# A change to a kernel

A Trainium2 kernel in Tile. Each change is traced through the code before it is run; then its result is given, and at the end why.

## The inputs

From the reference program:

~~~python
D_MODEL = 1024
BATCH = 1
SEQ = 1024
DEPTH = 1
GRID_W = 64
CTX_LEN = 256
N_MIXERS = 2
N_HY_LAYERS = (DEPTH + N_MIXERS - 1) // N_MIXERS
N_ML_LAYERS = DEPTH // N_MIXERS
EPS = 1e-6
SHORT_W = 3
HY_EMB_BANDS = 16
HY_EMB_DIM = 1 + 2 * HY_EMB_BANDS
HY_FILTER_WIDTH = 64
HY_MAX_DECAY = math.log(1e-2) / 0.3
HY_MIN_DECAY = math.log(1e-2) / 1.5
ML_INNER = 2 * D_MODEL
ML_HEADS = 4
ML_HEAD_DIM = ML_INNER // ML_HEADS
ML_QKV_BLOCK = 4
ML_N_BLOCKS = ML_INNER // ML_QKV_BLOCK
ML_CHUNK = 128
ML_NORM_EPS = 1e-5
FFN_HIDDEN = 2816
kernel_name = 'hyena_mlstm_prefix_dit'
~~~

The reference program's inputs, by name, type and shape:

~~~text
x: float32 [1, 1024, 1024]
c: float32 [1, 1024]
ctx: float32 [1, 256, 1024]
c_ctx: float32 [1024]
mod_w: float32 [1, 1024, 6144]
mod_b: float32 [1, 6144]
norm_g: float32 [1, 2, 1024]
final_g: float32 [1024]
hy_w_in: float32 [1, 1024, 3072]
hy_b_in: float32 [1, 3072]
hy_sc_w: float32 [1, 3, 3072]
hy_sc_b: float32 [1, 3072]
hy_f_w1: float32 [1, 33, 64]
hy_f_b1: float32 [1, 64]
hy_f_w2: float32 [1, 64, 64]
hy_f_b2: float32 [1, 64]
hy_f_w3: float32 [1, 64, 64]
hy_f_b3: float32 [1, 64]
hy_f_wout: float32 [1, 64, 2048]
hy_freq: float32 [1, 64]
hy_bias: float32 [1, 1024]
hy_w_out: float32 [1, 1024, 1024]
hy_b_out: float32 [1, 1024]
ml_w_in: float32 [0, 1024, 4096]
ml_conv_w: float32 [0, 3, 2048]
ml_conv_b: float32 [0, 2048]
ml_wq: float32 [0, 512, 4, 4]
ml_wk: float32 [0, 512, 4, 4]
ml_wv: float32 [0, 512, 4, 4]
ml_w_gate: float32 [0, 6144, 16]
ml_b_gate: float32 [0, 16]
ml_norm_w: float32 [0, 2048]
ml_skip: float32 [0, 2048]
ml_w_down: float32 [0, 2048, 1024]
ffn_w_up: float32 [1, 1024, 5632]
ffn_conv_w: float32 [1, 3, 3, 2816]
ffn_conv_b: float32 [1, 2816]
ffn_w_down: float32 [1, 2816, 1024]
~~~

## The kernel

This version passes the check below. Parts that the changes do not touch are left out, as marked.

~~~python
import math
from contextlib import ExitStack
import numpy as np
import concourse.bass as bass
import concourse.tile as tile
from concourse import mybir
from concourse._compat import with_exitstack
F32 = mybir.dt.float32
F32R = mybir.dt.float32r
AF = mybir.ActivationFunctionType
ALU = mybir.AluOpType
PSUM = bass.MemoryType.PSUM
DRAM = bass.MemoryType.DRAM
L = 1024
D = 1024
NF = 2048
FH = 2816
NHT = FH // 128
# ... lines 19 to 39 left out
class Kern:
    def __init__(self, ctx, tc, a):
        self.ctx, self.tc, self.nc, self.a = ctx, tc, tc.nc, a
    def pool(self, name, **kw):
        return self.ctx.enter_context(self.tc.tile_pool(name=name, **kw))
    def mm3(self, out, lh, ll, rh, rl, start, stop, **kw):
        mm = self.nc.tensor.matmul
        mm(out=out, lhsT=lh, rhs=rh, start=start, stop=False, **kw)
        mm(out=out, lhsT=lh, rhs=rl, start=False, stop=False, **kw)
        mm(out=out, lhsT=ll, rhs=rh, start=False, stop=stop, **kw)
    def split(self, hi, lo, src):
        self.nc.scalar.activation(out=hi, in_=src, func=AF.Copy)
        self.nc.vector.tensor_tensor(out=lo, in0=src, in1=hi.bitcast(F32), op=ALU.subtract)
    def bank(self, tag, name):
        pool = self.ps if tag == "mm" else self.pa
        return pool.tile([128, 512], F32, tag=tag, name=name, bufs=4)
    def run(self):
        nc, a, tc = self.nc, self.a, self.tc
        self.cp = self.pool("cp", bufs=1)
        self.wp = self.pool("wp", bufs=2)
        self.hp = self.pool("hp", bufs=1)
        self.xp = self.pool("xp", bufs=1)
        self.ps = self.pool("ps", bufs=4, space=PSUM)
        self.pas = self.ctx.enter_context(ExitStack())
        self.pa = self.pas.enter_context(self.tc.tile_pool(name="pa", bufs=4, space=PSUM))
        self.dr = self.pool("dr", bufs=1, space=DRAM)
        self.consts()
        self.wplan()
        with ExitStack() as s1:
            self.fp = s1.enter_context(tc.tile_pool(name="fp", bufs=2))
            s2 = s1.enter_context(ExitStack())
            self.sp = s2.enter_context(tc.tile_pool(name="sp", bufs=1))
            self.filter_loads()
            self.more_consts()
            self.first_loads()
            self.filter_mlp()
            self.mods_start(1, DV1)
            self.first_pre(0)
            self.mods_start(0, DV0)
            self.wsplit(1)
            self.hT, self.q = {}, {}
            with tc.high_priority():
                self.first_norm(0)
            self.wsplit(2)
            self.first_pre(1)
# ... lines 85 to 91 stand in the diff
            self.main = self.main_gen()
            self.weave(s1, s2)
            self.qsplit(0, 4, 8)
            for cp in range(2, 4):
                self.opmm(0, 0, cp)
                self.qsplit(1, 4 * cp - 8, 4 * cp - 4)
        self.fp = None
        self.op = self.pool("op", bufs=1)
        self.outproj()
        with ExitStack() as s:
            self.pas.close()
            self.pc = s.enter_context(tc.tile_pool(name="pc", bufs=2, space=PSUM))
# ... lines 104 to 106 left out
    def xtile(self, i, shape, name):
        return self.xp.tile(shape, F32, tag=f"x{i}", name=name)
    def weave(self, s1, s2):
        def switch():
            s2.close()
            self.np_ = s1.enter_context(self.tc.tile_pool(name="np", bufs=1))
# ... lines 113 to 125 left out
        for i, (name, t0, tm, t1) in enumerate(PLAN):
            n = make[name][0]
            for k in range(n):
                f = 2 * (k + 1) / n
                ev.append((t0 + (tm - t0) * f if f < 1 else tm + (t1 - tm) * (f - 1), i, k, name))
        ev.sort()
        gens, m = {}, 0
        for t, _, k, name in ev:
            while m < 26 and m < t - 1e-9:
                next(self.main)
                m += 1
            if name not in gens:
                gens[name] = make[name][1]()
            next(gens[name])
        for _ in self.main:
            pass
        for g in gens.values():
# ... lines 143 to 149 stand in the diff
        nc.scalar.activation(out=self.scl, in_=self.cvec, func=AF.Silu)
        self.mshift = {ch: cp.tile([128, KT], F32, name=f"mod{ch}") for ch in (0, 1, 3, 4)}
        self.invn = cp.tile([128, KT], F32, name="invn")
        dr = self.dr
        self.dk = dr.tile([16, 128, D], F32, name="dk")
        self.kd = dr.tile([16, 128, D], F32, name="kd")
        self.dz = [dr.tile([16, 128, 512], F32, name=f"dz{h}") for h in range(2)]
        self.dd = [dr.tile([16, 128, 512], F32, name=f"dd{h}") for h in range(2)]
        self.du = dr.tile([NHT, 128, L], F32, name="du")
        self.dx = dr.tile([8, 128, D], F32, name="dx")
        self.dg = [dr.tile([128, D], F32, name=f"dg{i}") for i in range(2)]
    def vec(self, name, shape, eng):
        t = self.cp.tile(shape, F32, name="v_" + name)
        eng.dma_start(out=t, in_=self.a[name])
        return t
    def more_consts(self):
        nc, a, cp = self.nc, self.a, self.cp
# ... lines 167 to 172 left out
        self.cw = self.vec("ffn_conv_w", [128, NHT, 9], nc.gpsimd)
        self.cb = self.vec("ffn_conv_b", [128, NHT], nc.gpsimd)
    def htile(self, k, th, hl, name, dt=F32R):
        return self.hp.tile([128, 512], dt, tag=f"h{hl}{k}_{th}", name=name)
    def ftile(self, tag, name, dt=F32, bufs=3):
        if tag in ("h", "l"):
            bufs = 4
        return self.fp.tile([128, 512], dt, tag=tag, name=name, bufs=bufs)
    def rp(self, name):
        return self.fp.tile([128, D], F32, tag="rp", name=name, bufs=4)
    def filter_loads(self):
        nc, a, sp = self.nc, self.a, self.sp
        fw = self.fp.tile([128, 512], F32, tag="az", name="fw", bufs=1)
        nc.vector.memset(fw, 0.0)
# ... lines 187 to 193 stand in the diff
            nc.scalar.dma_start(out=self.fv[64 * h:64 * h + 64], in_=a["f_vec"])
        for i, n in ((1, "hy_f_w2"), (2, "hy_f_w3")):
            for h in range(2):
                pr = slice(64 * h, 64 * h + 64)
                nc.gpsimd.dma_start(out=self.fw[i][pr, pr], in_=a[n])
    def filter_late(self):
        nc, a, sp = self.nc, self.a, self.sp
        self.woh = sp.tile([128, D], F32R, name="woh")
        self.wol = sp.tile([128, D], F32R, name="wol")
        self.split(self.woh, self.wol, self.wo)
        self.delta = sp.tile([128, D], F32, tag="delta", name="delta")
        nc.sync.dma_start(out=self.delta, in_=a["k_delta"].broadcast_to([128, D]))
        self.tneg = sp.tile([128, 16], F32, name="tneg")
# ... lines 207 to 211 left out
    def filter_mlp(self):
        nc, a, sp = self.nc, self.a, self.sp
        fv = self.fv
        self.s_h = sp.tile([128, 16, 128], F32R, name="s_h")
        self.s_l = sp.tile([128, 16, 128], F32R, name="s_l")
        zero = sp.tile([64, 1024], F32, tag="kacc", name="zero")
# ... lines 218 to 222 left out
        fb = self.cp.tile([128, 3], F32, name="fb")
        nc.vector.tensor_scalar(out=fb, in0=fv[:, 0:3], scalar1=fv[:, 3:4], scalar2=None, op0=ALU.mult)
        cur = [self.pos[hf][0:66] for hf in range(2)]
        for ly, w in enumerate(self.fw):
            for hf in range(2):
                p = self.bank("ax", f"mlp{hf}{ly}")
# ... lines 229 to 240 left out
        for hf in range(2):
            hv = cur[hf].rearrange("p (n i s) -> p n i s", n=8, i=16)
            for g in range(2):
                pr = slice(64 * g, 64 * g + 64)
                o = 64 * g + 32 * hf
                dh = self.s_h[pr, :, o:o + 32].rearrange("p i (n s) -> p n i s", n=8)
# ... lines 247 to 249 left out
    def mod_gen(self, ch, tags):
        nc, a = self.nc, self.a
        acc = self.rp(f"macc{ch}") if self.fp else self.op.tile([128, D], F32, tag="bc0", name=f"macc{ch}")
        for kt in range(KT):
# ... lines 254 to 290 left out
    def mods_start(self, ch, dv):
        nc = self.nc
        ps = [self.bank("mm", f"ms{ch}{h}") for h in range(2)]
        acc = [self.ftile("hl"[h], f"msa{ch}{h}") for h in range(2)]
# ... lines 295 to 298 left out
        for kt in range(KT):
# ... lines 300 to 312 left out
        for h in range(2):
            for j in range(4):
                js = slice(j * 128, j * 128 + 128)
                nc.tensor.matmul(out=p[:, h * 4 + j:h * 4 + j + 1], lhsT=acc[h][:, js], rhs=self.ones[:, 0:1], start=True, stop=True)
        self.mod_fin(ch, p)
    def rstd(self, ss, n, name):
        nc, cp = self.nc, self.cp
        v = cp.tile([128, n], F32, tag="rs_v", name=name + "v", bufs=2)
        nc.vector.tensor_scalar(out=v, in0=ss, scalar1=1.0 / D, scalar2=EPS, op0=ALU.mult, op1=ALU.add)
        r = cp.tile([128, n], F32, tag="rs_r", name=name + "r", bufs=2)
        nc.scalar.activation(out=r, in_=v, func=AF.Sqrt)
        nc.vector.reciprocal(out=r, in_=r)
        t = cp.tile([128, n], F32, tag="rs_t", name=name + "t", bufs=2)
        nc.vector.tensor_tensor(out=t, in0=r, in1=r, op=ALU.mult)
        nc.vector.tensor_tensor(out=t, in0=t, in1=v, op=ALU.mult)
        nc.vector.tensor_scalar(out=t, in0=t, scalar1=-0.5, scalar2=1.5, op0=ALU.mult, op1=ALU.add)
        nc.vector.tensor_tensor(out=r, in0=r, in1=t, op=ALU.mult)
        return r
    def norm_pre(self, xs, junk, name, mid=None):
        nc, cp = self.nc, self.cp
        ss = cp.tile([128, len(xs)], F32, tag="ss", name=name + "ss", bufs=2)
        for j, (x, _) in enumerate(xs):
# ... lines 335 to 338 left out
        for j, (x, xn) in enumerate(xs):
# ... lines 340 to 343 left out
    def norm_T(self, xs, g, sh, dst, tmpf, name):
        nc = self.nc
        for kt in range(KT):
# ... lines 347 to 354 left out
            hl = dst(kt)
            if hl:
                self.split(*hl, t)
    def first_loads(self):
# ... lines 359 to 365 left out
        for step in ORDER:
# ... lines 367 to 371 left out
            else:
                _, ch, k0, k1 = step
                for kt in range(k0, k1):
                    for h in range(2):
                        w = self.htile(n // 4, n % 4 // 2, "hl"[n % 2], f"mw{ch}_{kt}{h}", F32)
# ... lines 377 to 385 left out
    def first_norm(self, th):
        nc, a = self.nc, self.a
        xt = self.xin[th * 4:th * 4 + 4]
        def dst(kt):
# ... lines 390 to 405 left out
    def kern_gen(self, hf):
# ... lines 407 to 409 left out
        acc = self.kacc
        def s0(it, d):
# ... lines 412 to 417 left out
        def s1(it, d):
# ... lines 419 to 428 left out
            if i == 0:
# ... lines 430 to 435 left out
                pc = self.bank("ax", f"pc{hf}")
# ... lines 437 to 449 left out
        def s3(it, d):
            i, hf = it
            o = self.ftile("o", f"ko{i}{hf}")
            nc.scalar.activation(out=o, in_=d["p2"], func=AF.Copy)
            nc.sync.dma_start(out=self.dk[:, i * 8:i * 8 + 8, hf * 512:hf * 512 + 512], in_=o)
        yield from self.pipe(list(zip(OFF["k"], (s0, s1, s2, m2, s3))), [(i, hf) for i in range(15, -1, -1)])
# ... lines 456 to 459 left out
    def kspec_gen(self, hf):
        nc = self.nc
        cs = slice(hf * 512, hf * 512 + 512)
        pair = {}
        def ld(k2, d):
            if k2 % 2 == 0:
                pair[k2] = pair[k2 + 1] = r = self.rp(f"kr{k2}{hf}").rearrange("p (k c) -> p k c", k=2)
                nc.sync.dma_start(out=r, in_=self.dk[k2:k2 + 2, :, cs].rearrange("k p c -> p k c"))
        def lb(k2, d):
            d["bm"] = self.bmat("k_b", k2)
        def s1(k2, d):
            h = self.ftile("h", f"krh{k2}{hf}", F32R)
            l = self.ftile("l", f"krl{k2}{hf}", F32R)
            self.split(h, l, pair[k2][:, k2 % 2])
            d["hl"] = h, l
        def m1(k2, d):
            d["p"] = p = self.bank("ax", f"ks{k2}{hf}")
            self.mm3(p, *d["bm"], *d["hl"], True, True)
        def s2(k2, d):
            o = self.ftile("o", f"kso{k2}{hf}")
            nc.scalar.activation(out=o, in_=d["p"], func=AF.Copy)
            nc.sync.dma_start(out=self.kd[k2, :, cs], in_=o)
        yield from self.pipe(list(zip(OFF["s"], (ld, lb, s1, m1, s2))), range(16))
    def wplan(self):
        a = self.a
        seq = []
        for ct in range(8):
            seq += [(f"in{8 + ct}", a["hy_w_in"][8 + ct], None), (f"in{16 + ct}", a["hy_w_in"][16 + ct], None)]
# ... lines 488 to 494 stand in the diff
            name, src, cp = self.wseq[len(self.wraw)]
            raw = self.wp.tile([128, D], F32, tag="raw", name="wr" + name, bufs=2)
            nc.sync.dma_start(out=raw if cp is None else raw.rearrange("p (a b) -> p a b", a=2), in_=src)
            self.wraw.append(raw)
    def wsplit(self, n):
        nc = self.nc
        while len(self.wspl) < min(n, len(self.wseq)):
            i = len(self.wspl)
# ... lines 503 to 515 stand in the diff
                self.split(h, l, raw)
            else:
                for b in range(2):
                    bs = slice(b * 512, b * 512 + 512)
                    sc = self.invn[:, 2 * cp + b:2 * cp + b + 1]
                    nc.scalar.activation(out=h[:, bs], in_=raw[:, bs], func=AF.Copy, scale=sc)
                    nc.vector.scalar_tensor_tensor(out=l[:, bs], in0=raw[:, bs], scalar=sc, in1=h[:, bs].bitcast(F32), op0=ALU.mult, op1=ALU.subtract)
            self.wspl.append((h, l))
    def wnext(self, name):
        i = self.wi
        self.wi += 1
        assert self.wseq[i][0] == name, (self.wseq[i][0], name)
        self.wsplit(i + 1)
        self.wload(i + 3)
        self.wsplit(i + 2)
        return self.wspl[i]
    def proj(self, name, tags=("mm", "mm")):
        return self.projs([name], tags)[0]
    def projs(self, names, tags=("mm", "mm")):
        w = [self.wnext(n) for n in names]
        ps = [[self.bank(tags[h], f"{n}p{h}") for h in range(2)] for n in names]
        for h in range(2):
            for kt in range(KT):
                ks = slice(kt * 128, kt * 128 + 128)
                rh, rl = self.hT[kt, h]
                for p, (wh, wl) in zip(ps, w):
                    self.mm3(p[h], wh[:, ks], wl[:, ks], rh, rl, kt == 0, kt == KT - 1)
        return ps
    def inproj(self, ct, out, ps=None):
        nc = self.nc
        ps = ps or self.proj(f"in{ct}")
        pad = self.pads[self.npad % 2]
        self.npad += 1
        for h in range(2):
            nc.scalar.activation(out=pad[:, 1 + h * 512:513 + h * 512], in_=ps[h], func=AF.Identity, bias=self.b_in[:, ct:ct + 1])
# ... lines 551 to 555 left out
    def main_gen(self):
# ... lines 557 to 559 left out
        for ct in range(8):
            ps = self.projs([f"in{8 + ct}", f"in{16 + ct}"]) if ct == 0 else (None, None)
            x1 = self.xtile(2, [128, L], f"x1_{ct}")
# ... lines 563 to 582 left out
        for cp in range(2):
# ... lines 584 to 586 left out
    def zfft_a(self, hf):
# ... lines 588 to 590 left out
        def s0(q, d):
# ... lines 592 to 594 left out
        def s1(q, d):
# ... lines 596 to 613 left out
    def zfft_b(self, hf):
# ... lines 615 to 646 left out
        def s1(k2, d):
# ... lines 648 to 679 left out
    def gate_gen(self, hf):
# ... lines 681 to 685 left out
        def s0(ip, d):
# ... lines 687 to 689 left out
        def s1(ip, d):
# ... lines 691 to 721 left out
    def qsplit(self, th, c0, c1):
        nc, q = self.nc, self.q
        ts = slice(th * 512, th * 512 + 512)
        for ct in range(c0, c1):
# ... lines 726 to 730 left out
            self.split(h, l, x)
            q[ct, th] = (h, l)
    def opmm(self, th, dh, cp):
        if cp == 0:
            self.ops = [self.bank("mm" if dh == 0 else "ax", f"op{th}{dh}{j}") for j in range(4)]
        wh, wl = self.wnext(f"o{th}{dh}{cp}")
        for b in range(2):
            ct = 2 * cp + b
            bs = slice(b * 512, b * 512 + 512)
            qh, ql = self.q[ct, th]
            for j in range(4):
                js = slice(j * 128, j * 128 + 128)
                self.mm3(self.ops[j], qh[:, js], ql[:, js], wh[:, bs], wl[:, bs], ct == 0, ct == KT - 1)
    def outproj(self):
# ... lines 745 to 749 left out
        nc.vector.tensor_tensor(out=g1b, in0=g1b, in1=g1, op=ALU.mult)
        self.x1 = [self.xtile(t, [128, D], f"x1o_{t}") for t in range(8)]
        for th in range(2):
            x1 = self.x1[th * 4:th * 4 + 4]
            def load(j):
                t = th * 4 + j
                nc.sync.dma_start(out=x1[j], in_=a["x"][t * 128:t * 128 + 128])
                nc.vector.tensor_tensor(out=x1[j], in0=x1[j], in1=g1b, op=ALU.add)
            def evac(j, dh):
                ds = slice(dh * 512, dh * 512 + 512)
                t = op.tile([128, 512], F32, tag="ot", name=f"ot{th}{dh}{j}", bufs=2)
                nc.vector.tensor_tensor(out=t, in0=ps[j], in1=g1[:, ds], op=ALU.mult)
                nc.vector.tensor_tensor(out=x1[j][:, ds], in0=x1[j][:, ds], in1=t, op=ALU.add)
            if th:
                for cp in range(4):
                    self.opmm(th, 0, cp)
# ... lines 766 to 771 stand in the diff
                evac(cp, 0)
            ps = self.ops
            for j in range(4):
                evac(j, 1)
            for j in range(4):
                nc.sync.dma_start(out=self.dx[th * 4 + j], in_=x1[j])
            xn = [op.tile([128, D], F32, tag=f"xn{j}", name=f"xn{th}{j}") for j in range(4)]
            xs = [(x1[j], xn[j]) for j in range(4)]
            self.norm_pre(xs, lambda: op.tile([128, D], F32, tag="junk", name="junk2"), f"n2{th}")
            if th == 0:
                self.braw = [self.xtile(j, [128, 2, 512], f"braw{j}") for j in range(4)]
                self.B = {}
# ... lines 784 to 789 stand in the diff
        return self.braw[kt % 4][:, kt // 4]
    def braw1(self, name):
# ... lines 792 to 798 stand in the diff
        self.B[("11", "21")[kt // 4], kt % 4] = (h, l)
        return h, l
# ... lines 801 to 820 stand in the diff
            return
        raws = []
        for n, i in (("g", NHT + b), ("a", b)):
            r = self.wp.tile([128, D], F32, tag="raw", name=f"wru{n}{b}", bufs=2)
# ... lines 825 to 830 stand in the diff
            return
        self.up_load(b)
        g, a = self.upraw.pop(b)
        lo, hi = slice(0, 512), slice(512, 1024)
        A = {}
        def hl(which, h, l, src, eng):
            nc.scalar.activation(out=h, in_=src, func=AF.Copy)
            eng.tensor_tensor(out=l, in0=src, in1=h.bitcast(F32), op=ALU.subtract)
            for i, w in enumerate(which):
                A[w] = h[:, i * 512:i * 512 + 512], l[:, i * 512:i * 512 + 512]
# ... lines 841 to 847 stand in the diff
        tt(out=s12[:, hi], in0=s12[:, lo], in1=g[:, lo], op=ALU.subtract)
        tt(out=s43[:, hi], in0=g[:, lo], in1=a[:, lo], op=ALU.subtract)
        tt(out=s43[:, lo], in0=g[:, hi], in1=s12[:, hi], op=ALU.subtract)
        h, l = (op.tile([128, D], F32R, tag=f"xn{i}", name=f"s12{x}{b}") for i, x in enumerate("hl"))
        hl(("S1", "S2"), h, l, s12, nc.vector)
        h, l = (op.tile([128, D], F32R, tag=f"xn{2 + i}", name=f"s43{x}{b}") for i, x in enumerate("hl"))
        hl(("S4", "S3"), h, l, s43, nc.gpsimd)
# ... lines 855 to 1015 stand in the diff
def _r12(x):
    m, e = np.frexp(x)
    return np.ldexp(np.rint(m * 4096.0) / 4096.0, e)
def _hilo(x):
    hi = _r12(x)
    lo = _r12(x - hi)
    return hi.astype(np.float32), lo.astype(np.float32)
def _constants():
    p = np.arange(128)
    n2, n1s = p // 4, p % 4
    A = np.zeros((128, 128))
    for k2 in range(16):
        for s in range(8):
            m, ri = s // 2, s % 2
            ang = 2 * np.pi * ((n2 * k2) % 32) / 32
            if k2 == 0:
                col = np.ones(128) if ri == 0 else (-1.0) ** n2
            else:
                col = np.cos(ang) if ri == 0 else -np.sin(ang)
            A[:, k2 * 8 + s] = col * (n1s == m)
    Az = np.concatenate([A[0:64], A[0:64]])
    n1 = np.arange(64)
    k1 = np.arange(64)
    B = np.zeros((16, 128, 128))
    Bi = np.zeros((16, 128, 128))
    for k2 in range(1, 16):
        th = 2 * np.pi * ((n1[:, None] * (k2 + 32 * k1)[None, :]) % NF) / NF
        c, s = np.cos(th), np.sin(th)
        B[k2, 0::2, :64] = c
        B[k2, 1::2, :64] = s
        B[k2, 0::2, 64:] = -s
        B[k2, 1::2, 64:] = c
        Bi[k2, :64, 0::2] = c.T
        Bi[k2, 64:, 0::2] = -s.T
# ... lines 1050 to 1053 left out
    th = 2 * np.pi * ((n1[:, None] * k[None, :]) % NF) / NF
# ... lines 1055 to 1087 left out
    time = 4 * i[None, :] + n1s[:, None] + 64 * n2[:, None]
# ... lines 1089 to 1094 left out
    bh, bl = _hilo(B)
# ... lines 1096 to 1155 left out
~~~

## The check

Each version is built for the chip and then run in the instruction-level simulator with its race detector on. The run must end, and the outputs must be finite and agree with the reference within bounds. A version can fail by a data race, a semaphore race, a deadlock, NaN or inf, wrong values, a read of memory that it has not written, or a refusal by the build. The simulator fills memory that was never written with NaN and refuses most reads of bytes that still belong to an earlier tile. Tile gives a tile its slot at its first write; tiles of one tag take their slots in the order in which the code first writes them, while other ready work may be reordered; a deadlock over slots is found when the kernel is built.

## Change 1, to the kernel above

~~~diff
--- before.py
+++ after.py
@@ -85,7 +85,7 @@
             self.first_norm(1)
             self.filter_late()
             self.kern0 = self.kern_gen(0)
-            self.pads = [self.xtile(i, [128, L + 2], f"pad{i}") for i in range(2)]
+            self.pads = [self.xtile(i, [128, L + 32], f"pad{i}")[:, 0:L + 2] for i in range(2)]
             for p in self.pads:
                 nc.vector.memset(p[:, 0:1], 0.0)
                 nc.vector.memset(p[:, L + 1:L + 2], 0.0)
@@ -143,7 +143,7 @@
             assert next(g, None) is None
     def consts(self):
         nc, a, cp = self.nc, self.a, self.cp
-        self.ones = cp.tile([128, 128], F32, name="ones")
+        self.ones = cp.tile([128, 136], F32, name="ones")[:, 0:128]
         nc.vector.memset(self.ones, 1.0)
         self.cvec = self.vec("c", [128, KT], nc.sync)
         self.scl = cp.tile([128, KT], F32, name="scl")
@@ -187,7 +187,7 @@
         self.fw = [fw[0:66 if i == 0 else 128, 128 * i:128 * i + 128] for i in range(3)]
         pos = self.rp("pos")
         self.pos = [pos[:, h * 512:h * 512 + 512] for h in range(2)]
-        self.fv = sp.tile([128, 4], F32, name="fv")
+        self.fv = sp.tile([128, 32], F32, name="fv")[:, 0:4]
         for h in range(2):
             nc.sync.dma_start(out=self.pos[h][0:66], in_=a["k_pos"][:, h * 512:h * 512 + 512])
             nc.scalar.dma_start(out=self.fw[0][33 * h:33 * h + 33, 64 * h:64 * h + 64], in_=a["hy_f_w1"])
@@ -488,7 +488,7 @@
         seq += [(f"in{ct}", a["hy_w_in"][ct], None) for ct in range(8)]
         wo = a["hy_w_out"].rearrange("(j a p) d -> j p a d", a=2, p=128)
         seq += [(f"o{th}{dh}{cp}", wo[cp][:, :, dh * 512:dh * 512 + 512], cp) for th in range(2) for dh in range(2) for cp in range(4)]
-        self.wseq, self.wraw, self.wspl, self.wi, self.uspl = seq, [], [], 0, []
+        self.wseq, self.wraw, self.wspl, self.wi = seq, [], [], 0
     def wload(self, n):
         nc = self.nc
         while len(self.wraw) < min(n, len(self.wseq)):
@@ -503,13 +503,6 @@
             self.wload(i + 1)
             name, _, cp = self.wseq[i]
             raw = self.wraw[i]
-            if name in self.late:
-                i = self.late[name]
-                hl = tuple([self.htile(2 * i + b, 0, hl, f"w{hl}{name}{b}") for b in range(2)] for hl in "hl")
-                for b in range(2):
-                    self.split(hl[0][b], hl[1][b], raw[:, b * 512:b * 512 + 512])
-                self.wspl.append(hl)
-                continue
             h = self.wp.tile([128, D], F32R, tag="wh", name="wh" + name, bufs=2)
             l = self.wp.tile([128, D], F32R, tag="wl", name="wl" + name, bufs=2)
             if cp is None:
@@ -766,6 +759,8 @@
                     load(cp)
             ps = self.ops
             for cp in range(4):
+                if th == 1 and cp == 2:
+                    self.up_classic()
                 self.opmm(th, 1, cp)
                 if th == 0:
                     load(cp)
@@ -784,6 +779,8 @@
             else:
                 t = [op.tile([128, 2, 512], F32, tag=f"bc{j}", name=f"b12_{j}") for j in range(2)]
                 self.b12 = [t[j // 2][:, j % 2] for j in range(4)]
+                self.b22s = [op.tile([128, 512], F32, tag=("nt", "ot")[j // 2], name=f"b22_{j}", bufs=2) for j in range(4)]
+                self.tsum = {}
             self.norm_T(xs, self.mshift[4], self.mshift[3], self.b0 if th == 0 else self.b1, self.braw0 if th == 0 else self.braw1, f"n2{th}")
     def braw0(self, name):
         kt = int(name[-1])
@@ -792,7 +789,7 @@
         kt = int(name[-1])
         if kt < 4:
             return self.b12[kt]
-        self.b22 = self.op.tile([128, 512], F32, tag="nt", name=name, bufs=2)
+        self.b22 = self.b22s[kt % 4]
         return self.b22
     def b0(self, kt):
         h, l = (self.op.tile([128, 512], F32R, tag=f"h2{x}{kt}", name=f"b{x}{kt}") for x in "hl")
@@ -801,20 +798,23 @@
     def b1(self, kt):
         nc, j = self.nc, kt % 4
         r, b12 = self.braw[j], self.b12[j]
-        def put(which, out, in0, in1, k, th):
+        def keep(which, src, k, th):
+            h, l = (self.htile(k, th, x, f"t{which}{x}{j}") for x in "hl")
+            self.split(h, l, src)
+            self.B[which, j] = (h, l)
+        def sub(out, in0, in1):
             nc.vector.tensor_tensor(out=out, in0=in0, in1=in1, op=ALU.subtract)
-            h, l = (self.htile(k, th, x, f"t{which}{x}{j}") for x in "hl")
-            self.split(h, l, out)
-            self.B[f"T{which}", j] = (h, l)
         if kt < 4:
-            put(1, r[:, 0], b12, r[:, 0], j, 0)
+            keep("12", b12, 4 + j, 1)
             return None
+        b22 = self.b22
         hl = self.xp.tile([128, 2, 512], F32R, tag=f"x{kt}", name=f"b22hl{j}")
         self.B["22", j] = (hl[:, 0], hl[:, 1])
-        self.split(hl[:, 0], hl[:, 1], self.b22)
-        put(2, r[:, 0], self.b22, r[:, 0], 4 + j, 0)
-        put(3, b12, self.b22, b12, j, 1)
-        put(4, r[:, 1], r[:, 1], r[:, 0], 4 + j, 1)
+        self.split(hl[:, 0], hl[:, 1], b22)
+        self.tsum[1, j] = lambda: (sub(r[:, 0], b12, r[:, 0]), keep("T1", r[:, 0], j, 0))
+        self.tsum[2, j] = lambda: (sub(r[:, 0], b22, r[:, 0]), keep("T2", r[:, 0], j, 1))
+        self.tsum[3, j] = lambda: (sub(b12, b22, b12), keep("T3", b12, 4 + j, 1))
+        self.tsum[4, 3 - j] = lambda: (sub(r[:, 1], r[:, 1], r[:, 0]), keep("T4", r[:, 1], 4 + j, 0))
         return None
     def up_load(self, b):
         if b >= NHT:
@@ -825,6 +825,20 @@
             self.nc.sync.dma_start(out=r, in_=self.a["ffn_w_up"][i])
             raws.append(r)
         self.upraw[b] = raws
+    def up_classic(self):
+        self.upraw, self.A = {}, {}
+        self.up_load(0)
+        g, a = self.upraw.pop(0)
+        gh = self.wp.tile([128, D], F32R, tag="wh", name="gh0", bufs=2)
+        gl = self.wp.tile([128, D], F32R, tag="wl", name="gl0", bufs=2)
+        self.split(gh, gl, g)
+        A = self.A[0] = {}
+        for i in range(2):
+            s = slice(i * 512, i * 512 + 512)
+            h, l = (self.htile(4 + i, 0, x, f"ac{x}{i}") for x in "hl")
+            self.split(h, l, a[:, s])
+            A[f"A1{i + 1}"] = gh[:, s], gl[:, s]
+            A[f"A2{i + 1}"] = h, l
     def up_prep(self, b):
         nc, op = self.nc, self.op
         if b >= NHT:
@@ -841,7 +855,7 @@
         gh = self.wp.tile([128, D], F32R, tag="wh", name=f"gh{b}", bufs=2)
         gl = self.wp.tile([128, D], F32R, tag="wl", name=f"gl{b}", bufs=2)
         hl(("A11", "A12"), gh, gl, g, nc.vector)
-        s12 = self.xtile(2, [128, D], f"s12_{b}")
+        s12 = self.xtile(2, [128, D], f"s12_{b}") if b > 1 else op.tile([128, D], F32, tag="junk", name="s12_1")
         s43 = self.xtile(3, [128, D], f"s43_{b}")
         tt = nc.gpsimd.tensor_tensor
         tt(out=s12[:, lo], in0=a[:, lo], in1=a[:, hi], op=ALU.add)
@@ -855,161 +869,314 @@
         h, l = (op.tile([128, 512], F32R, tag=t, name=f"a22{x}{b}", bufs=2) for t, x in (("ot", "h"), ("nt", "l")))
         hl(("A22",), h, l, a[:, hi], nc.gpsimd)
         self.A[b] = A
-    def up_mm(self, b, out, wa, wb, start, stop):
+    def up_mm(self, b, out, wa, wb, start=False, stop=True):
         ah, al = self.A[b][wa]
         for j in range(4):
             js = slice(j * 128, j * 128 + 128)
             bh, bl = self.B[wb, j]
             self.mm3(out, ah[:, js], al[:, js], bh, bl, start and j == 0, stop and j == 3, skip_group_check=not start)
+    def up_half(self, pad, at, h):
+        nc = self.nc
+        ps = [self.bank("mm", f"uc{r}{h}") for r in range(2)]
+        for r, p in enumerate(ps):
+            for k in range(2):
+                self.up_mm(0, p, f"A{r + 1}{k + 1}", f"{k + 1}{h + 1}", k == 0)
+        nc.scalar.activation(out=pad[:, 1 + 8 * h:9 + 8 * h, 1:65], in_=ps[0].rearrange("p (r c) -> p r c", r=8), func=AF.Copy)
+        nc.scalar.activation(out=at[:, h * 512:h * 512 + 512], in_=ps[1], func=AF.Copy)
+    def up_tail(self, b, pad, at):
+        nc = self.nc
+        acc = self.pc.tile([128, L], F32, tag="acc", name=f"facc{b}", bufs=2)
+        av = acc.rearrange("p (r c) -> p r c", r=16)
+        nc.scalar.activation(out=av, in_=pad[:, 1:17, 1:65], func=AF.Identity, scale=self.cw[:, b, 4:5], bias=self.cb[:, b:b + 1])
+        for i in range(9):
+            if i == 4:
+                continue
+            dy, dx = divmod(i, 3)
+            nc.vector.scalar_tensor_tensor(out=av, in0=pad[:, dy:dy + 16, dx:dx + 64], scalar=self.cw[:, b, i:i + 1], in1=av, op0=ALU.mult, op1=ALU.add)
+        s = self.xtile(0, [128, L], f"fs{b}")
+        nc.scalar.activation(out=s, in_=acc, func=AF.Silu)
+        nc.vector.tensor_tensor(out=s, in0=at, in1=s, op=ALU.mult)
+        nc.sync.dma_start(out=self.du[b], in_=s)
+        self.A.pop(b)
     def ffn_up(self):
         nc, op = self.nc, self.op
-        pads = [op.tile([128, 18, 66], F32, name=f"fpad{i}", tag=f"fpad{i}") for i in range(2)]
-        for p in pads:
+        pads = []
+        for i in range(2):
+            p = op.tile([128, 1216], F32, name=f"fpad{i}", tag=f"fpad{i}")
             nc.gpsimd.memset(p, 0.0)
-        self.upraw, self.A = {}, {}
-        s0, tail = {}, {}
+            pads.append(p[:, 0:18 * 66].rearrange("p (r c) -> p r c", r=18))
+        s0, at, x = {}, {}, {}
         mods = self.mod_gen(5, None)
-        self.up_prep(0)
-        for b in range(NHT + 1):
+        at[0] = op.tile([128, D], F32, tag="macc", name="at0")
+        def p1(b):
+            s0[b] = self.bank("mm", f"s0_{b}")
+            self.up_mm(b, s0[b], "A11", "11", True)
+            x[b] = self.bank("mm", f"ux{b}")
+            nc.scalar.activation(out=x[b], in_=s0[b], func=AF.Copy)
+        def p2(b):
+            self.up_mm(b, x[b], "A12", "21")
+            nc.scalar.activation(out=pads[b % 2][:, 1:9, 1:65], in_=x.pop(b).rearrange("p (r c) -> p r c", r=8), func=AF.Copy)
+        def p4(b):
+            self.up_mm(b, s0[b], "A22", "T4")
+            nc.scalar.activation(out=at[b][:, 0:512], in_=s0.pop(b), func=AF.Copy)
+        self.up_half(pads[0], at[0], 0)
+        self.up_prep(1)
+        p1(1)
+        p2(1)
+        for k in sorted(self.tsum):
+            self.tsum[k]()
+        self.up_half(pads[0], at[0], 1)
+        for b in range(1, NHT + 1):
             if b < NHT:
                 self.up_prep(b + 1)
-                if b == NHT - 1:
-                    self.down_plan()
-                    self.wsplit(self.wi + 2)
-                    self.usplit(2)
-                s0[b] = self.bank("mm", f"s0_{b}")
-                self.up_mm(b, s0[b], "A11", "11", True, True)
-                x = self.bank("mm", f"ux{b}")
-                nc.scalar.activation(out=x, in_=s0[b], func=AF.Copy)
-            if b:
-                self.up_mm(b - 1, s0[b - 1], "A22", "T4", False, True)
-                tail.pop(b - 1)()
+                if b > 1:
+                    p1(b)
+            if b > 1:
+                p4(b - 1)
+            self.up_tail(b - 1, pads[(b - 1) % 2], at.pop(b - 1))
             if b == NHT:
                 break
             pad = pads[b % 2]
-            pv = pad[:, 1:17, 1:65]
             z = self.bank("mm", f"uz{b}")
             pu = op.tile([128, 2, 512], F32, tag="junk", name=f"pu{b}")
             p5, u2 = pu[:, 0], pu[:, 1]
-            at = op.tile([128, D], F32, tag="macc", name=f"at{b}") if b % 2 else self.xtile(1, [128, D], f"at{b}")
-            self.up_mm(b, z, "S1", "T1", True, True)
+            at[b] = self.xtile(1, [128, D], f"at{b}") if b % 2 else op.tile([128, D], F32, tag="macc", name=f"at{b}")
+            self.up_mm(b, z, "S1", "T1", True)
             nc.scalar.activation(out=p5, in_=z, func=AF.Copy)
-            self.up_mm(b, s0[b], "S2", "T2", False, True)
+            self.up_mm(b, s0[b], "S2", "T2")
             nc.scalar.activation(out=u2, in_=s0[b], func=AF.Copy)
-            self.up_mm(b, x, "A12", "21", False, True)
-            nc.scalar.activation(out=pad[:, 1:9, 1:65], in_=x.rearrange("p (r c) -> p r c", r=8), func=AF.Copy)
-            self.up_mm(b, z, "S4", "22", False, True)
+            if b == NHT - 1:
+                self.down_start()
+            if b > 1:
+                p2(b)
+            self.up_mm(b, z, "S4", "22")
             nc.vector.tensor_tensor(out=pad[:, 9:17, 1:65], in0=z.rearrange("p (r c) -> p r c", r=8), in1=u2.rearrange("p (r c) -> p r c", r=8), op=ALU.add)
-            self.up_mm(b, s0[b], "S3", "T3", False, True)
-            nc.vector.tensor_tensor(out=at[:, 512:1024], in0=s0[b], in1=p5, op=ALU.add)
-            def finish(b=b, pad=pad, pv=pv, at=at):
-                nc.scalar.activation(out=at[:, 0:512], in_=s0.pop(b), func=AF.Copy)
-                acc = self.pc.tile([128, L], F32, tag="acc", name=f"facc{b}", bufs=2)
-                av = acc.rearrange("p (r c) -> p r c", r=16)
-                nc.scalar.activation(out=av, in_=pv, func=AF.Identity, scale=self.cw[:, b, 4:5], bias=self.cb[:, b:b + 1])
-                for i in range(9):
-                    if i == 4:
-                        continue
-                    dy, dx = divmod(i, 3)
-                    nc.vector.scalar_tensor_tensor(out=av, in0=pad[:, dy:dy + 16, dx:dx + 64], scalar=self.cw[:, b, i:i + 1], in1=av, op0=ALU.mult, op1=ALU.add)
-                s = self.xtile(0, [128, L], f"fs{b}")
-                nc.scalar.activation(out=s, in_=acc, func=AF.Silu)
-                nc.vector.tensor_tensor(out=s, in0=at, in1=s, op=ALU.mult)
-                nc.sync.dma_start(out=self.du[b], in_=s)
-                self.A.pop(b)
-            tail[b] = finish
+            self.up_mm(b, s0[b], "S3", "T3")
+            nc.vector.tensor_tensor(out=at[b][:, 512:1024], in0=s0[b], in1=p5, op=ALU.add)
             if b >= 2:
                 next(mods, None)
-    def usplit(self, n):
+    def down_start(self):
+        NK = NHT // 2
+        P = lambda p, k0, k1: [(p, k) for k in range(k0, k1)]
+        def mix(a, b):
+            r, i = [], 0
+            for n, x in enumerate(a):
+                r.append(x)
+                while i < len(b) and i * len(a) < (n + 1) * len(b):
+                    r.append(b[i])
+                    i += 1
+            return r
+        self.dseq = (P(1, 0, 5) + mix(P(2, 0, 8), P(1, 5, NK)) + P(2, 8, NK) + P(6, 0, 2) + mix(P(5, 0, 9), P(6, 2, NK)) + P(5, 9, NK)
+                     + P(7, 0, 2) + mix(P(3, 0, NK), P(7, 2, 7)) + P(7, 7, NK) + P(4, 0, NK))
+        self.pseq = []
+        for p, k in self.dseq:
+            for x in [(5, k)] * (p == 6) + [(p, k)]:
+                if x not in self.pseq:
+                    self.pseq.append(x)
+        assert len(self.pseq) == len(self.dseq) == 7 * NK and len(set(self.dseq)) == 7 * NK
+        self.draw, self.dhl, self.cache, self.ring, self.slot = {}, {}, {}, 0, 0
+        op = self.op
+        tags = [f"h2{x}{k}" for k in range(8) for x in "hl"]
+        cache = [lambda n, t=t: op.tile([128, 512], F32, tag=t, name=n) for t in tags]
+        self.cacheb = {}
+        def wide(n, i):
+            if i % 2 == 0:
+                self.cacheb[i // 2] = op.tile([128, D], F32, tag=f"xn{i // 2}", name=n)
+            return self.cacheb[i // 2][:, i % 2 * 512:i % 2 * 512 + 512]
+        self.cachef = cache + [lambda n, i=i: wide(n, i) for i in range(6)]
+        for n in range(7):
+            self.down_load(n)
+        for n in range(4):
+            self.down_prep(n)
+    def rtile(self, name):
+        kinds = ("raw", "wh", "wl", "raw", "wh", "wl", 4, 5, 6, 7, "xn3")
+        k = kinds[self.ring % len(kinds)]
+        self.ring += 1
+        if isinstance(k, int):
+            return self.xtile(k, [128, D], name)
+        if k == "xn3":
+            return self.op.tile([128, D], F32, tag=k, name=name)
+        return self.wp.tile([128, D], F32, tag=k, name=name, bufs=2)
+    def down_load(self, n):
+        if n >= len(self.pseq):
+            return
         nc = self.nc
-        while len(self.uspl) < min(n, 2 * NHT):
-            th, kt = divmod(len(self.uspl), NHT)
-            ur = self.op.tile([128, 512], F32, tag="nt", name=f"ur{th}{kt}", bufs=2)
-            nc.sync.dma_start(out=ur, in_=self.du[kt, :, th * 512:th * 512 + 512])
-            h = self.htile(kt % 8, 1, "h", f"uh{th}{kt}")
-            l = self.htile(kt % 8, 1, "l", f"ul{th}{kt}")
-            self.split(h, l, ur)
-            self.uspl.append((h, l))
-    def down_plan(self):
-        a = self.a
-        LAST = 4
-        for i in range(2 * LAST):
-            self.late[f"d{i // LAST}{NHT - LAST + i % LAST}"] = i % LAST
-        self.wseq += [(f"d{th}{kt}", a["ffn_w_down"][kt * 128:kt * 128 + 128], None) for th in range(2) for kt in range(NHT)]
+        p, k = self.pseq[n]
+        K = k + NHT // 2
+        w, u = self.a["ffn_w_down"], self.du
+        lo, hi = slice(0, 512), slice(512, 1024)
+        def ld(t, sl, src):
+            nc.sync.dma_start(out=t[:, sl], in_=src)
+        def wr(kk, sl):
+            return w[kk * 128:kk * 128 + 128, sl]
+        full = slice(0, 1024)
+        plan = {
+            1: [[(lo, u[k][:, lo]), (hi, wr(k, lo))]],
+            2: [[(lo, u[K][:, lo]), (hi, wr(K, lo))]],
+            5: [[(full, u[k])], [(full, wr(k, full))], [(lo, u[K][:, hi]), (hi, wr(K, hi))]],
+            6: [],
+            7: [[(full, u[k])], [(lo, wr(k, hi)), (hi, wr(K, hi))]],
+            3: [[(lo, u[K][:, lo]), (hi, wr(K, hi))]],
+            4: [[(lo, u[K][:, hi]), (hi, wr(K, lo))]],
+        }[p]
+        r = []
+        for i, parts in enumerate(plan):
+            t = self.rtile(f"dr{p}_{k}_{i}")
+            for sl, src in parts:
+                ld(t, sl, src)
+            r.append((t[:, lo], t[:, hi]))
+        self.draw[p, k] = r
+    def down_prep(self, n):
+        if n >= len(self.pseq):
+            return
+        nc = self.nc
+        p, k = self.pseq[n]
+        r = self.draw.pop((p, k))
+        vt, gt = nc.vector.tensor_tensor, nc.gpsimd.tensor_tensor
+        if p in (1, 2):
+            a, b = r[0]
+        elif p == 5:
+            (a11, a21), (b11, b12), (a22, b22) = r
+            gt(out=a21, in0=a21, in1=a22, op=ALU.add)
+            gt(out=b12, in0=b12, in1=b11, op=ALU.subtract)
+            a, b = a21, b12
+            ca, cb = (self.cachef[2 * k + i](f"c{i}_{k}") for i in range(2))
+            self.cache[k] = ca, cb
+        elif p == 6:
+            a, b = self.cache[k]
+        elif p == 7:
+            (a11, a21), (b12, b22) = r
+            gt(out=a11, in0=a11, in1=a21, op=ALU.subtract)
+            gt(out=b22, in0=b22, in1=b12, op=ALU.subtract)
+            a, b = a11, b22
+        elif p == 3:
+            a, b = r[0]
+            vt(out=a, in0=a, in1=self.cache[k][0], op=ALU.subtract)
+        else:
+            a, b = r[0]
+            gt(out=b, in0=b, in1=self.cache[k][1], op=ALU.subtract)
+        hl = []
+        for src in (a, b):
+            i = self.slot % 16
+            self.slot += 1
+            g, i = divmod(i, 4)
+            kt, th = ((i, 0), (i, 1), (4 + i, 1), (4 + i, 0))[g]
+            h, l = (self.htile(kt, th, x, f"d{x}{p}_{k}_{len(hl)}") for x in "hl")
+            self.split(h, l, src)
+            hl.append((h, l))
+        if p == 5:
+            vt(out=ca, in0=a, in1=a11, op=ALU.subtract)
+            vt(out=cb, in0=b22, in1=b, op=ALU.subtract)
+        self.dhl[p, k] = hl
+    def down_mm(self, n, js=range(4)):
+        p, k = self.dseq[n]
+        (ah, al), (bh, bl) = self.dhl[p, k]
+        bank = self.bA if p in (1, 6, 7, 4) else self.bB
+        first = p in (1, 2) and k == 0
+        for j in js:
+            c = slice(j * 128, j * 128 + 128)
+            self.mm3(bank[j], ah[:, c], al[:, c], bh, bl, first, k == NHT // 2 - 1, skip_group_check=not first)
     def ffn_down(self):
         nc, a, op = self.nc, self.a, self.op
+        vt, gt = nc.vector.tensor_tensor, nc.gpsimd.tensor_tensor
         g2 = self.g2
-        self.x1 = [self.xtile(t, [128, D], f"x1r_{t}") for t in range(8)]
+        lo, hi = slice(0, 512), slice(512, 1024)
+        NK = NHT // 2
+        self.bA = [self.bank("mm", f"dA{j}") for j in range(4)]
+        self.bB = [self.bank("ax", f"dB{j}") for j in range(4)]
+        self.x1 = {}
+        def resid(t):
+            self.x1[t] = self.xtile(t, [128, D], f"x1r_{t}")
+            nc.sync.dma_start(out=self.x1[t], in_=self.dx[t])
+        def four(tags, name):
+            r = []
+            for t in tags:
+                w = op.tile([128, 1216 if t[0] == "f" else D], F32, tag=t, name=name + t)
+                r += [w[:, lo], w[:, hi]]
+            return r
         fg = op.tile([128, D], F32, tag="bc1", name="fg")
         nc.sync.dma_start(out=fg, in_=a["final_g"].broadcast_to([128, D]))
+        N = len(self.dseq)
         LAST = 4
-        for th in range(2):
-            ps = [[self.bank("mm" if dh == 0 else "ax", f"dn{th}{j}{dh}") for dh in range(2)] for j in range(4)]
-            def mms(j, kts, dhs=(0, 1)):
-                js = slice(j * 128, j * 128 + 128)
-                for dh in dhs:
-                    for kt, uh, ul, wh, wl in kts:
-                        self.mm3(ps[j][dh], uh[:, js], ul[:, js], wh[dh], wl[dh], kt == 0, kt == NHT - 1)
-            group = []
-            for kt in range(NHT):
-                if 10 <= kt < 14:
-                    t = th * 4 + kt - 10
-                    nc.sync.dma_start(out=self.x1[t], in_=self.dx[t])
-                wh, wl = self.wnext(f"d{th}{kt}")
-                if not isinstance(wh, list):
-                    wh, wl = ([w[:, dh * 512:dh * 512 + 512] for dh in range(2)] for w in (wh, wl))
-                self.usplit(th * NHT + kt + 3)
-                uh, ul = self.uspl[th * NHT + kt]
-                group.append((kt, uh, ul, wh, wl))
-                if (th and kt == 0) or kt >= NHT - LAST:
-                    continue
-                if kt == 0:
-                    for dh in (1, 0):
-                        for j in range(4):
-                            mms(j, group, (dh,))
-                else:
-                    for j in range(4):
-                        mms(j, group)
-                group = []
-            if th == 0:
-                self.wsplit(self.wi + 2)
-            for j in range(4):
-                mms(j, group)
-                self.finish(th, j, ps[j], g2, fg)
-    late = {}
-    def finish(self, th, j, ps, g2, fg):
-        nc, op = self.nc, self.op
-        n = f"{th}{j}"
-        t = th * 4 + j
-        y = op.tile([128, D], F32, tag=f"xn{j % 2}", name="y" + n)
-        ss = op.tile([128, 2], F32, tag="ss2", name="ssf" + n, bufs=2)
-        jk = op.tile([128, D], F32, tag="junk", name="jk" + n)
-        halves = [slice(0, 512), slice(512, 1024)]
-        last = th == 1 and j >= 2
-        yf = y
-        if last and j == 3:
-            yf = op.tile([128, D], F32, tag="macc", name="yf")
-        for dh, ds in enumerate(halves):
-            nc.vector.tensor_tensor(out=y[:, ds], in0=ps[dh], in1=g2[:, ds], op=ALU.mult)
-            nc.vector.tensor_tensor(out=y[:, ds], in0=y[:, ds], in1=self.x1[t][:, ds], op=ALU.add)
-            nc.scalar.activation(out=jk[:, ds], in_=y[:, ds], func=AF.Square, accum_out=ss[:, dh:dh + 1])
-            if last:
-                nc.vector.tensor_tensor(out=yf[:, ds], in0=y[:, ds], in1=fg[:, ds], op=ALU.mult)
-        s1 = op.tile([128, 1], F32, tag="ss1", name="sst" + n, bufs=2)
-        nc.vector.tensor_tensor(out=s1, in0=ss[:, 0:1], in1=ss[:, 1:2], op=ALU.add)
-        r = self.rstd(s1, 1, "rf" + n)
-        o = op.tile([128, D], F32, tag=f"xn{2 + j % 2}", name="of" + n)
-        dst = self.a["out"][t * 128:t * 128 + 128]
-        if last:
-            for dh, ds in enumerate(halves):
-                if j == 3 and dh == 0:
-                    nc.vector.tensor_scalar(out=o[:, ds], in0=yf[:, ds], scalar1=r, scalar2=None, op0=ALU.mult)
-                else:
-                    nc.scalar.activation(out=o[:, ds], in_=yf[:, ds], func=AF.Copy, scale=r)
-                nc.sync.dma_start(out=dst[:, ds], in_=o[:, ds])
-        else:
-            nc.vector.scalar_tensor_tensor(out=o, in0=y, scalar=r, in1=fg, op0=ALU.mult, op1=ALU.mult)
-            nc.sync.dma_start(out=dst, in_=o)
+        for n in range(N - LAST):
+            self.down_load(n + 7)
+            self.down_prep(n + 4)
+            p, k = self.dseq[n]
+            if (p, k) == (1, 4):
+                for t in range(4):
+                    resid(t)
+            if (p, k) == (7, NK - 3):
+                for t in range(4, 8):
+                    resid(t)
+            self.down_mm(n)
+            if k < NK - 1:
+                continue
+            if p == 1:
+                p1 = four(("fpad0", "fpad1"), "p1")
+                for j in range(4):
+                    nc.scalar.activation(out=p1[j], in_=self.bA[j], func=AF.Copy)
+            elif p == 2:
+                for j in range(4):
+                    vt(out=p1[j], in0=self.bB[j], in1=p1[j], op=ALU.add)
+                    gt(out=p1[j], in0=p1[j], in1=g2[:, lo], op=ALU.mult)
+                    gt(out=self.x1[j][:, lo], in0=self.x1[j][:, lo], in1=p1[j], op=ALU.add)
+            elif p == 6:
+                u2 = four(("junk", "macc"), "u2")
+                for j in range(4):
+                    nc.scalar.activation(out=u2[j], in_=self.bA[j], func=AF.Copy)
+            elif p == 5:
+                p5 = four(("fpad0", "fpad1"), "p5")
+                for j in range(4):
+                    nc.scalar.activation(out=p5[j], in_=self.bB[j], func=AF.Copy)
+            elif p == 7:
+                for j in range(4):
+                    vt(out=p5[j], in0=self.bA[j], in1=p5[j], op=ALU.add)
+                self.yf = []
+                for j in range(4):
+                    y = self.x1[4 + j][:, hi]
+                    gt(out=p5[j], in0=p5[j], in1=g2[:, hi], op=ALU.mult)
+                    gt(out=y, in0=y, in1=p5[j], op=ALU.add)
+                    self.sq(4 + j, 1, y, p5[j])
+                    gt(out=y, in0=y, in1=fg[:, hi], op=ALU.mult)
+            elif p == 3:
+                for j in range(4):
+                    vt(out=u2[j], in0=self.bB[j], in1=u2[j], op=ALU.add)
+                for j in range(4):
+                    y = self.x1[j]
+                    vt(out=u2[j], in0=u2[j], in1=g2[:, hi], op=ALU.mult)
+                    vt(out=y[:, hi], in0=y[:, hi], in1=u2[j], op=ALU.add)
+                    self.sq(j, 0, y[:, lo], u2[j])
+                    self.sq(j, 1, y[:, hi], u2[j])
+                    r = self.rfin(j)
+                    nc.vector.scalar_tensor_tensor(out=y, in0=y, scalar=r, in1=fg, op0=ALU.mult, op1=ALU.mult)
+                    nc.sync.dma_start(out=a["out"][j * 128:j * 128 + 128], in_=y)
+        for j in range(4):
+            for n in range(N - LAST, N):
+                self.down_mm(n, [j])
+            t = 4 + j
+            y = self.x1[t]
+            o = op.tile([128, 512], F32, tag="ot", name=f"dt{j}", bufs=2)
+            jk = op.tile([128, 512], F32, tag="nt", name=f"dj{j}", bufs=2)
+            vt(out=o, in0=self.bA[j], in1=g2[:, lo], op=ALU.mult)
+            vt(out=y[:, lo], in0=y[:, lo], in1=o, op=ALU.add)
+            self.sq(t, 0, y[:, lo], jk)
+            vt(out=y[:, lo], in0=y[:, lo], in1=fg[:, lo], op=ALU.mult)
+            r = self.rfin(t)
+            dst = a["out"][t * 128:t * 128 + 128]
+            nc.scalar.activation(out=y[:, hi], in_=y[:, hi], func=AF.Copy, scale=r)
+            nc.sync.dma_start(out=dst[:, hi], in_=y[:, hi])
+            nc.vector.tensor_scalar(out=y[:, lo], in0=y[:, lo], scalar1=r, scalar2=None, op0=ALU.mult)
+            nc.sync.dma_start(out=dst[:, lo], in_=y[:, lo])
+    ssf = {}
+    def sq(self, t, h, y, junk):
+        if t not in self.ssf:
+            self.ssf[t] = self.op.tile([128, 2], F32, tag=f"ss2{t}", name=f"ssf{t}")
+        self.nc.scalar.activation(out=junk, in_=y, func=AF.Square, accum_out=self.ssf[t][:, h:h + 1])
+    def rfin(self, t):
+        ss = self.ssf[t]
+        s1 = self.op.tile([128, 1], F32, tag="ss1", name=f"sst{t}", bufs=2)
+        self.nc.vector.tensor_tensor(out=s1, in0=ss[:, 0:1], in1=ss[:, 1:2], op=ALU.add)
+        return self.rstd(s1, 1, f"rf{t}")
 @with_exitstack
 def hyena_ffn_kernel(ctx: ExitStack, tc: tile.TileContext, a):
     Kern(ctx, tc, a).run()
~~~

### Trace

1. The hunks in order:
- `pads`, `ones` and `fv` become views of slightly wider tiles.
- `wplan` and `wsplit` lose `uspl` and the `late` branch.
- `outproj` calls `up_classic()` before `opmm(1, 1, 2)`, and makes `b22s` (tags nt, ot) and `tsum`.
- `braw1` and `b1` keep B12 in h(4+j)_1 and B22 in x4..x7, and defer T1..T4 into `tsum` lambdas.
- `up_classic` uses raw, wh, wl and h4_0, h5_0.
- `up_prep` puts `s12` of block 1 in junk.
- `up_mm`, `up_half`, `up_tail` and `ffn_up` are restructured over four mm banks.
- `down_start`, `rtile`, `down_load`, `down_prep`, `down_mm`, `ffn_down`, `sq` and `rfin` replace the old down projection by seven products. Their raw tiles come from a ring over raw, wh, wl, x4..x7 and xn3.

2. Views and removed names. `[:, 0:128]`, `[:, 0:4]` and `[:, 0:L + 2]` keep the shapes that consumers see. Growth is 8, 28 and 30 floats per tile, too small for a space sum. `late` is removed both from `wsplit` and from the class, and `uspl` loses its users, `usplit` and the old `ffn_down`. These close.

3. `up_classic` placement: can the wh/raw order lock? `wnext("o111")` has split o111 and o112 and loaded o113. Then `up_load(0)` takes raw slots after o112 and o113; `gh0` takes the wh slot of o111; then `opmm(1,1,2)` splits o113 into the wh slot of o112. `wrua0` waits at worst for the split of o113, which waits for the matmuls of o112, which wait for neither `gh0` nor `wrua0`. There is no cycle. `self.upraw, self.A = {}, {}` is set here, before `ffn_up` reads either.

4. T sums. `sub(r[:, 0], b12, r[:, 0])` gives T1 = B12-B11. `sub(r[:, 0], b22, r[:, 0])` gives T2 = B22-T1, T3 is B22-B12, and T4 is B21-T2. With S1 = A21+A22, S2 = S1-A11, S3 = A11-A21 and S4 = A12-S2, the lower-left block is P1+P6+P7+A22·T4, so the sign agrees with plain accumulation. Sorted keys run all (1,j), then (2,j), (3,j), (4,·), so each in-place update follows the one it needs. Each lambda captures the locals of its own `b1` call.

5. T3 is traced before `up_half(..., 1)`, which still reads "12" from h(4+j)_1. T3's first write must wait for those matmuls. Those need B12, B22, the block-0 weights and banks uc01 and uc11, none of which wait for T3. Ready work may be moved ahead, so this closes. T4 for j = 0, 1 waits on h4_0 and h5_0 in the same way. `s43_1` in x3 waits for `braw3`, which is released after T4 for j = 3; that needs only free h3 and h7 tags. `A22` of block 1 in ot/nt waits for `b22s`, released by the T3 subtractions.

6. Banks in `ffn_up`. uc00, uc10, s0_1 and ux1 fill the four mm banks; uc01 and uc11 reuse the first two. At b = 1 z takes a freed bank. At b = 2 the live ones are s0_1, s0_2 and ux2; `p4(1)` frees s0_1 and uz2 fits. The in-place accumulation onto `s0` and `x` without `start` relies on bits set by earlier matmuls. For `x`, which a ScalarE copy fills, ScalarE writes leave the bits unchanged, as the Trainium skill's PSUM page states. Every earlier use of these banks wrote all 512 columns, and the matmuls of `opmm` wrote them over 128 partitions, so the bits are set there. This closes.

7. `down_start` at b = 21. Ring positions 0..6 give raw, wh, wl, raw, wh, wl, x4. The second wh waits for `p2(21)`, and x4 waits for `up_mm(b, z, "S4", "22")`; neither depends on a down tile. Four preps fill h0..3_0 (T1) and h0..3_1 (T2), whose last readers are already traced. This closes.

8. Order of `dseq`, with NK = 11: 77 entries. The tail `P(7, 7, NK) + P(4, 0, NK)` puts (7,7) at 62, (7,8) at 63, (7,9) at 64, (7,10) at 65 and (4,0)..(4,10) at 66..76. `pseq` moves (5,k) ahead of (6,k) only, so its tail from the P7/P3 part on has the same positions: pseq[70] = (4,4), pseq[71] = (4,5), pseq[72] = (4,6), pseq[75] = (4,9).

9. Which tags do the last loads take, given that x4..x7 are also wanted by `resid`? `if (p, k) == (7, NK - 3)` fires at n = 63 and does `self.x1[t] = self.xtile(t, ...)` for t = 4..7, each first written by the DMA from `dx`. Before that, iteration 63 has traced `down_load(70)`. Loads 71..76 come at n = 64..69, after the residual tiles.

Ring use through load 70, by the number of lists in `plan`: P1 11×1, P2 11×1, P5 11×3 = 33, P6 0, P3 11, P7 11×2 = 22, and P4 entries 0..4, 5. The sum is 11+11+33+0+11+22+5 = 93. `kinds` has 11 entries, and 93 mod 11 = 5. So (4,5) takes index 5, wl; (4,6) index 6, x4; (4,7) x5; (4,8) x6; (4,9) x7; (4,10) xn3.

10. Can x4 be given to dr4_6? `xp` has bufs=1 and `xtile` sets no other count. The tag order on x4 is x1r_4 (n = 63), then dr4_6_0 (n = 65). The second needs the release of the first, after all its accessors. The last ones are in the closing loop: `vt(out=y[:, lo], in0=y[:, lo], in1=o, op=ALU.add)` and the out DMA for t = 4. `o` comes from `self.bA[0]` after `self.down_mm(n, [j])` for n = 73..76, accumulated after (4,6) at n = 72. `down_mm(72)` reads the split of dr4_6, which needs its load, which needs x4. The cycle is: load (4,6) → release of x1r_4 → final bA[0] → product (4,6) → load (4,6).

11. Can reordering escape it? Putting dr4_6 on x4 before x1r_4 would change the tag's first-write order, which is fixed by the code. No second slot exists. x1r_4 cannot be released earlier either, since its hi half is updated at the end of P7 and its lo half only after P4. The same holds for x5..x7. The cycle does not depend on a schedule.

12. Remaining places. The P5 loads take three ring tiles each, so four outstanding loads could ask for 12 of 11; `down_prep(n + 4)` is traced after `down_load(n + 7)` but does not depend on it, so that wait resolves. GpSimd operands in the down path (`p1`, `p5`, `x1`, `g2`, `fg`, the ring tiles and the cache tiles) are all SBUF. `bA` accumulates P1, P6, P7, P4, which is U2, then U3, then the lower-left block, with copies between; the algebra is sound. `resid(0..3)` use x0..x3, which the ring never takes.

13. Ranking: the arithmetic and the earlier slot reuse hold. The ring's return to x4..x7 after the residual rows have taken those single slots is a certain circular wait, met when slots are assigned in the build. The forecast is a deadlock over slots, found before any value is computed.

Verdict before the run: it deadlocks (chance of passing: 4 in 100).

### Result

The version deadlocked.

~~~text
DeadlockException: Deadlock detected!
Tile dr4_6_0_11132 (needed by I-11133, InstDMACopy from kernel.py::1009) is waiting for a slot of tag 'x4' of pool 'xp' (bufs=1); all of that tag's slots are held by x1r_4_11088.
Tile dr4_7_0_11180 (needed by I-11181, InstDMACopy from kernel.py::1009) is waiting for a slot of tag 'x5' of pool 'xp' (bufs=1); all of that tag's slots are held by x1r_5_11090.
Tile dr4_8_0_11204 (needed by I-11205, InstDMACopy from kernel.py::1009) is waiting for a slot of tag 'x6' of pool 'xp' (bufs=1); all of that tag's slots are held by x1r_6_11092.
Tile dr4_9_0_11228 (needed by I-11229, InstDMACopy from kernel.py::1009) is waiting for a slot of tag 'x7' of pool 'xp' (bufs=1); all of that tag's slots are held by x1r_7_11094.
If the tiles on a line above must be live at the same time, raise bufs= for their tag or give some of them another tag.
  line 1319, in kernel: with tile.TileContext(nc) as tc:
~~~

## Trying a fix

Steps 9 to 11 hold: `dr4_6_0`..`dr4_9_0` wait on x4..x7, held by `x1r_4`..`x1r_7`; the ring must drop those tags once the residuals are placed. Step 12 missed a second fault: `bB` keeps product 2 when product 5 begins, so `first` must include 5.

~~~diff
--- before.py
+++ after.py
@@ -989,7 +989,7 @@
         for n in range(4):
             self.down_prep(n)
+    kinds = ("raw", "wh", "wl", "raw", "wh", "wl", 4, 5, 6, 7, "xn3")
     def rtile(self, name):
-        kinds = ("raw", "wh", "wl", "raw", "wh", "wl", 4, 5, 6, 7, "xn3")
-        k = kinds[self.ring % len(kinds)]
+        k = self.kinds[self.ring % len(self.kinds)]
         self.ring += 1
         if isinstance(k, int):
@@ -1073,5 +1073,5 @@
         (ah, al), (bh, bl) = self.dhl[p, k]
         bank = self.bA if p in (1, 6, 7, 4) else self.bB
-        first = p in (1, 2) and k == 0
+        first = p in (1, 2, 5) and k == 0
         for j in js:
             c = slice(j * 128, j * 128 + 128)
@@ -1109,4 +1109,5 @@
                 for t in range(4, 8):
                     resid(t)
+                self.kinds = ("raw", "wh", "wl", "raw", "wh", "wl", "xn3")
             self.down_mm(n)
             if k < NK - 1:
~~~

From ring count 93, modulo 7 gives wl, raw, wh, wl, xn3, raw for loads 71 to 76. Their earlier holders are released by preparations that need no later load, and no new space is taken. Product 5 now overwrites `bB` after the product 2 sum has read it, and product 3 adds to it as the algebra needs. What remains is a race or wrong value in the unrun code, or a misfit in left-out lines; a pass is more likely than not. Chance of passing: 80 in 100.

The patched version stopped with an error in the simulator.

~~~text
RuntimeError: Attempt to read from psum tensor dA0_9369 but that data is in the middle of an accumulation group. 
~~~

### A second try, on top of the first

The slot deadlock is gone, and a fault that it hid shows. The simulator refuses a read of `dA0`, the bank `bA[0]`, as inside an open accumulation group. In `down_mm`, (1,0) opens the group with `skip_group_check=False`, while (1,1) to (1,10) run with it True, so the closing `stop` at k = 10 likely goes unrecorded and the copy into `p1[0]` meets the group still open. The `not first` argument sets this off; `up_mm` instead uses one setting from start to stop. Products 1, 2 and 5 each begin a group and can be tracked throughout; 6, 7, 4 and 3 add to closed sums and keep the skip. Banks `dB0` to `dB3` have the same slip, which the same line mends.

~~~diff
--- before.py
+++ after.py
@@ -1073,8 +1073,9 @@
         (ah, al), (bh, bl) = self.dhl[p, k]
         bank = self.bA if p in (1, 6, 7, 4) else self.bB
-        first = p in (1, 2, 5) and k == 0
+        group = p in (1, 2, 5)
+        first = group and k == 0
         for j in js:
             c = slice(j * 128, j * 128 + 128)
-            self.mm3(bank[j], ah[:, c], al[:, c], bh, bl, first, k == NHT // 2 - 1, skip_group_check=not first)
+            self.mm3(bank[j], ah[:, c], al[:, c], bh, bl, first, k == NHT // 2 - 1, skip_group_check=not group)
     def ffn_down(self):
         nc, a, op = self.nc, self.a, self.op
~~~

Each tracked group now opens at k = 0 and closes at k = 10 before its copy or addition reads the bank. Within one bank no other product falls between them. The later additions follow the pattern of `up_mm`, whose reads precede this one in the code. No slot or matmul value changes. The residual risk is a wrong value or a race in the closing code, not yet seen to run; a pass is likely. Chance of passing: 87 in 100.

The patched version passed the check.

The patched version passed, so slots, values and group flags hold in the simulator; it was not run on a chip. The patch cures the cycle: the last six loads leave x4 to x7. The `skip_group_check` edit alone only lets the checker see the groups close. No run tested `p in (1, 2, 5)` alone. "the ring must drop those tags" is too strong: other tags for the residual rows would also break the cycle. Given up are four ring places; `down_load` could choose tags by product instead.

## Why change 1 failed

Tiles of one tag take its slots in code order, and a load may not wait for a tile whose release needs that load. Before the change the down projection loaded its weights into `raw` and its activations into `nt`, so the residual rows shared no slot with a later load.

Two more rules follow. A bank that serves a new sum where its written bits are set must be restarted, unless its old data are overwritten first, as a ScalarE copy does for `x` in `ffn_up`: the corner sums need P5 and then P5+P3, while `bB` still held P2. The Trainium skill's PSUM page states that a matmul without the first flag adds where the written bit is set.

The simulator must also see a group's stop with the same checking as its start. `up_mm` kept that, and the old down projection passed no `skip_group_check` at all. The first patched run stopped on this; the second, with one setting per product, passed.

On a chip. The build stops while the instructions are being ordered, so no program exists and nothing reaches a chip.

The trace in hindsight. Steps 9 to 11 decided it.

Step 12 is false twice. "the algebra is sound": `first = p in (1, 2) and k == 0` never restarts `bB`, so P5 adds onto P2; by the code that would give wrong values, though no run reached them with that line. The patched version restarts it. Step 13's "the arithmetic and the earlier slot reuse hold" repeats this error as to the arithmetic. "could ask for 12 of 11": in `pseq` P5 and P6 alternate and P6 loads nothing, so four loads hold at most two P5, and four loads of any kind take at most eight ring tiles (four P7 loads).

No step looked at `skip_group_check` in `down_mm`, on which the first patched run stopped.

Step 6, "Every earlier use of these banks wrote all 512 columns", was not shown: the closing matmuls printed in `mods_start` write single columns of `p` with `start=True`, and the bank of `p`, like the body of `mod_gen`, stands in left-out lines. The passing run agrees with its outcome in the simulator.

To carry over. When a rotating ring of single-slot tags shares slots with tiles held to the end, count the ring index of each load traced after those tiles, and check that their release does not need that load. When one PSUM bank serves several products in turn, check which first matmul restarts it, and that one `skip_group_check` setting covers each group from start to stop.
